# A change to a kernel

A Trainium2 kernel in Tile for eight cores. Each change is traced through the code before it is run; then its result is given, and at the end why.

## The inputs

From the reference program:

~~~python
D_MODEL = 1024
BATCH = 1
SEQ = 512
DEPTH = 1
HEAD_DIM = 64
ATTN_WIDTH = D_MODEL // 2
N_ATTN_HEADS = ATTN_WIDTH // HEAD_DIM
N_KV_HEADS = 2
KV_WIDTH = N_KV_HEADS * HEAD_DIM
WINDOW = 128
BLOCK = 128
ROPE_THETA = 500000.0
ROTARY_DIM = HEAD_DIM // 4
POOL_WINDOWS = (2, 4, 8, 16)
N_POOL_GROUPS = len(POOL_WINDOWS)
POOL_WIDTH = D_MODEL // 2
POOL_GROUP_WIDTH = POOL_WIDTH // N_POOL_GROUPS
MIX_WIDTH = ATTN_WIDTH + POOL_WIDTH
IN_WIDTH = ATTN_WIDTH + 2 * KV_WIDTH + POOL_WIDTH
D_FF = 2816
EPS = 1e-6
kernel_name = 'hybrid_window_gqa_multiscale_pool_macaron'
_drawn_inputs = setup_float32
def setup_float32(seed: int = 0) -> dict:
    key = jax.random.key(0)
    ks = jax.random.split(key, 18)
    f32 = jnp.float32
    L = DEPTH
    def nrm(k, shape, scale):
        return jax.random.normal(k, shape, f32) * scale
    def gain(k, shape, s=0.05):
        return 1.0 + s * jax.random.normal(k, shape, f32)
    return {
        'x': nrm(ks[0], (BATCH, SEQ, D_MODEL), 1.0),
        'ffn1_norm': gain(ks[1], (L, D_MODEL)),
        'ffn1_w_gate': nrm(ks[2], (L, D_MODEL, D_FF), D_MODEL ** -0.5),
        'ffn1_w_up': nrm(ks[3], (L, D_MODEL, D_FF), D_MODEL ** -0.5),
        'ffn1_w_down': nrm(ks[4], (L, D_FF, D_MODEL), D_FF ** -0.5),
        'mix_norm': gain(ks[5], (L, D_MODEL)),
        'w_in': nrm(ks[6], (L, D_MODEL, IN_WIDTH), D_MODEL ** -0.5),
        'sink_logits': nrm(ks[7], (L, N_ATTN_HEADS), 0.5),
        'pool_w': nrm(ks[8], (L, N_POOL_GROUPS, POOL_GROUP_WIDTH, POOL_GROUP_WIDTH), POOL_GROUP_WIDTH ** -0.5),
        'pool_scale': gain(ks[9], (L, POOL_WIDTH), 0.1),
        'w_out': nrm(ks[10], (L, MIX_WIDTH, D_MODEL), MIX_WIDTH ** -0.5),
        'ffn2_norm': gain(ks[11], (L, D_MODEL)),
        'ffn2_w_gate': nrm(ks[12], (L, D_MODEL, D_FF), D_MODEL ** -0.5),
        'ffn2_w_up': nrm(ks[13], (L, D_MODEL, D_FF), D_MODEL ** -0.5),
        'ffn2_w_down': nrm(ks[14], (L, D_FF, D_MODEL), D_FF ** -0.5),
        'final_norm': gain(ks[15], (D_MODEL,)),
    }
def setup_float32(seed=0):
    import zlib
    import numpy as np
    out = dict(_drawn_inputs(seed))
    spreads = {}
    factors = {'sink_logits': 64.0, 'ffn2_norm': 3.277}
    for name, (base, spread) in spreads.items():
        noise = np.random.default_rng([zlib.crc32(name.encode()), seed]).standard_normal(out[name].shape)
        drawn = base * np.exp(spread * noise) if base else spread * noise
        out[name] = jnp.asarray(drawn.astype(out[name].dtype))
    for name, factor in factors.items():
        out[name] = (out[name] * factor).astype(out[name].dtype)
    return out
def setup_inputs():
    return {k: jnp.asarray(v).astype(jnp.bfloat16) for k, v in setup_float32(0).items()}
~~~

## The kernel

This version passes the check below. Parts that the changes do not touch are left out, as marked.

~~~python
import ml_dtypes
import numpy as np
import concourse.bass as bass
from concourse import mybir
from concourse.masks import make_identity
from concourse.replica_groups import get_cc_xor_peer_info
BF = mybir.dt.bfloat16
F32 = mybir.dt.float32
ACT = mybir.ActivationFunctionType
ALU = mybir.AluOpType
AX = mybir.AxisListType
GROUPS = [list(range(8))]
S, D, FS, EPS = 512, 1024, 352, 1e-6
KT = D // 128
MS = (0, 2, 1)
Y1C = [(0, 4), (4, 2), (6, 2)]
Y2C = [(0, 16), (16, 16), (32, 16), (48, 16)]
X2C = [(0,), (4, 5, 6, 7), (1, 2, 3)]
WINS = (2, 4, 8, 16)
def input_shard_spec():
    t = ("core_a", "core_b", "hbm")
    spec = {}
    for f in ("ffn1", "ffn2"):
        spec[f + "_w_gate"] = (None, None, t)
        spec[f + "_w_up"] = (None, None, t)
        spec[f + "_w_down"] = (None, t, None)
    return spec
def _tables():
    pos = np.arange(S, dtype=np.float64)
    inv = 500000.0 ** (-np.arange(0, 16, 2, dtype=np.float64) / 16)
    ang = pos[:, None] * inv[None, :]
    cos = np.ones((64, S))
    sin = np.zeros((64, S))
    for i in range(16):
        cos[i] = np.cos(ang[:, i % 8])
        sin[i] = np.sin(ang[:, i % 8])
    cos = np.concatenate([cos, cos], 0)
    sin = np.concatenate([sin, sin], 0)
    rope = np.stack([cos, sin, cos / 8, sin / 8], 1)
    rope = rope.reshape(128, 4, 8, 64).transpose(2, 0, 1, 3).astype(np.float32)
    perm = np.zeros((128, 128), np.float32)
    for b in (0, 64):
        for i in range(8):
            perm[b + i + 8, b + i] = -1.0
            perm[b + i, b + i + 8] = 1.0
    mask = np.zeros((8, 128, 320), np.float32)
    band = np.zeros((8, 64, 4, 64), np.float32)
    halo = np.zeros((8, 8, 8, 2, 4, 64), np.float32)
    for r in range(8):
        q = r * 64 + np.arange(128) % 64
        k = (r - 2) * 64 + np.arange(320)
        ok = (np.abs(q[:, None] - k[None, :]) <= 128) & (k >= 0)[None, :] & (k < S)[None, :]
        mask[r] = np.where(ok, 0.0, -1e30)
        for gi, w in enumerate(WINS):
            h = w // 2
            for t in range(64):
                tg = r * 64 + t
                row = np.zeros(S)
                for lo, hi in ((tg - h, tg + h - 1), (tg - h + 1, tg + h)):
                    a, b = max(lo, 0), min(hi + 1, S)
                    row[a:b] += 0.5 / (b - a)
                row[tg] -= 1.0
                band[r, :, gi, t] = row[r * 64:r * 64 + 64]
                if r > 0:
                    halo[r, r - 1, :, 1, gi, t] = row[r * 64 - 8:r * 64]
                if r < 7:
                    halo[r, r + 1, :, 0, gi, t] = row[r * 64 + 64:r * 64 + 72]
    band = band.reshape(8, 64, 2, 2, 64).transpose(0, 2, 1, 3, 4).reshape(8, 128, 2, 64)
    halo = halo.reshape(8, 64, 2, 2, 2, 64).transpose(0, 3, 1, 2, 4, 5).reshape(8, 128, 2, 2, 64)
    b16 = ml_dtypes.bfloat16
    sel = (np.arange(8)[:, None] % 4 == np.arange(4)[None, :]).astype(np.float32)
    return rope, perm.astype(b16), mask.astype(b16), band.astype(b16), halo.astype(b16), sel
def kernel(tc, ins, outs):
    nc = tc.nc
    out = outs[0]
    rope_d, perm_d, mask_d, band_d, halo_d, sel_d = (nc.inline_tensor(a, name=n) for a, n in zip(_tables(), ("t_rope", "t_perm", "t_mask", "t_band", "t_halo", "t_sel")))
    ET = mybir.EngineType
    with tc.sbuf_pool(name="sb", bufs=1) as sb, tc.psum_pool(name="ps", bufs=1) as ps:
        def T(shape, dt, name, tag=None):
            return sb.tile(shape, dt, name=name, tag=tag or name)
        def B(i, shape, name, dt=F32):
            return ps.tile(shape, dt, name=name, tag=f"b{i}")
        x_tok = T([128, 4, D], BF, "x_tok")
        ident = T([128, 128], BF, "ident")
        grow_a = T([8, 128], BF, "grow_a")
        grow_b = T([24, 128], BF, "grow_b")
        wg = {f: T([128, KT, 384], BF, f + "g", "wg") for f in ("ffn1",)}
        wu = {f: T([128, KT, FS], BF, f + "u", "wu") for f in ("ffn1",)}
        wd = {f: T([128, 3, D], BF, f + "d") for f in ("ffn1", "ffn2")}
        x_own = T([64, D], BF, "x_own")
        w_in = T([128, KT, 1280], BF, "w_in")
        w_out = T([128, KT, D], BF, "w_out")
        rope = T([128, 4, 64], F32, "rope")
        mask1 = T([128, 320], BF, "mask1")
        mask = T([128, 4, 321], BF, "mask")
        band = T([128, 2, 64], BF, "band")
        halo = T([128, 2, 2, 64], BF, "halo")
        perm = T([128, 128], BF, "perm")
        sink = T([1, 8], BF, "sink")
        pool_w = T([128, 4, 128], BF, "pool_w")
        pool_s = T([128, 512], BF, "pool_s")
        ones = T([128, 128], BF, "ones")
        eps_t = T([128, 1], F32, "eps_t")
        halfI = T([128, 128], BF, "halfI")
        gf1 = T([128, KT], F32, "gf1")
        gfb = T([128, 24], F32, "gfb")
        kT_all = T([128, 12, 64], BF, "kT_all")
        V2 = T([128, 12, 128], BF, "V2")
        Vw = T([128, 3, 128], BF, "Vw")
        pc_h = [[T([128, 256], BF, f"pc_h{b}{e}") for e in range(2)] for b in range(2)]
        one_f = T([1, 1], F32, "one_f")
        sel = T([8, 4], F32, "sel")
        rz = T([128, 4, 128], BF, "rz")
        qbd = T([128, 4, 128], BF, "qbd")
        y1_dst = [T([128, 8, n, 64], BF, f"y1d{c}") for c, (_, n) in enumerate(Y1C)]
        x2_dst = [T([128, 8, len(c), 64], BF, f"x2d{i}") for i, c in enumerate(X2C)]
        r2_dst = T([128, 8, 64], F32, "r2_dst")
        y2_dst = [T([128, 8, 8, n], BF, f"y2d{c}") for c, (_, n) in enumerate(Y2C)]
        o_dst = [T([128, D], BF, f"o_dst{c}") for c in range(len(Y2C))]
        shared = [t[:] for t in (*y1_dst, *x2_dst, r2_dst, *y2_dst, kT_all, V2, *pc_h[0], *pc_h[1], *o_dst)]
        warm = T([128, 512], BF, "warm")
        def load(dst, src, after=None):
            d = nc.sync.dma_start(out=dst, in_=src)
            if after is not None:
                tc.add_manual_dep(d.ins, after.ins.name, mybir.DependencyInfo(mybir.DependencyClass.Sync, mybir.DependencyReason.DATA), reason="keeps the DMA queues free for the exchange")
            return d
        def wview(n):
            return ins[n][0].rearrange("(k p) f -> p k f", p=128)
        def load_gu(f, k0, k1, after=None):
            load(wg[f][:, k0:k1, 0:FS], wview(f + "_w_gate")[:, k0:k1], after)
            load(wu[f][:, k0:k1], wview(f + "_w_up")[:, k0:k1], after)
        def load_d(f, after=None):
            d_v = ins[f + "_w_down"][0]
            load(wd[f][:, 0:2], d_v[0:256].rearrange("(k p) d -> p k d", p=128), after)
            load(wd[f][0:64, 2], d_v[256:320], after)
            load(wd[f][96:128, 2], d_v[320:352], after)
        def pack_u(f, k0, k1):
            nc.gpsimd.tensor_copy(wg[f][:, k0:k1, FS:384], wu[f][:, k0:k1, 320:FS])
        def rstd(ps_ap, out_ap, tmp_ap):
            nc.scalar.activation(tmp_ap, ps_ap, ACT.Ln, bias=eps_t[0:ps_ap.shape[0]], scale=1.0 / D)
            return nc.scalar.activation(out_ap, tmp_ap, ACT.Exp, scale=-0.5)
        def mm(o, l, r, start=False, stop=False):
            return nc.tensor.matmul(o, lhsT=l, rhs=r, start=start, stop=stop)
        nc.vector.memset(warm[:], 0.0)
# ... lines 145 to 154 left out
        with tc.collective(replica_groups=GROUPS, shared_outs=shared, sems=24) as cc, tc.manual_schedule(engines={ET.PE, ET.Activation, ET.DVE, ET.Pool, ET.SP}):
            nsem = iter(cc.sems)
            def mo(o, l, r, start=False, stop=False):
                return nc.tensor.matmul(o, lhsT=l, rhs=r, start=start, stop=stop, skip_group_check=True)
            def exchange(dst, src, tile=None, **kw):
                s = next(nsem)
                inc = cc.remote_dma_broadcast_einops(dst, src, remote_sem=s, **kw)
                cc.wait_inc(s, inc, acquire=[dst if tile is None else tile[:]])
                return cc.last_trigger
            def heat(bank, n, name):
                w = B(bank, [128, 512], name)
                for i in range(n):
                    mm(w[:], warm[:, 0:128], warm[:], True, True)
            nc.scalar.dma_start(out=grow_a[:], in_=ins["ffn1_norm"][0].rearrange("(k p) -> k p", p=128))
            nc.scalar.dma_start(out=sel[:], in_=sel_d[:, :])
            for i, n in enumerate(("mix_norm", "ffn2_norm")):
                nc.scalar.dma_start(out=grow_b[8 * i:8 * i + 8], in_=ins[n][0].rearrange("(k p) -> k p", p=128))
            nc.scalar.dma_start(out=grow_b[16:24], in_=ins["final_norm"][:].rearrange("(k p) -> k p", p=128))
            nc.scalar.dma_start(out=sink[:], in_=ins["sink_logits"][:, :])
            nc.scalar.preload_act_table_set("natural_log_exp_and_others")
            xv = ins["x"][0].rearrange("(t p) d -> p t d", p=128)
            load(x_tok[:, 0], xv[:, 0])
            load(x_tok[:, 1], xv[:, 1])
            load_gu("ffn1", 0, 2)
            for t in (2, 3):
                load(x_tok[:, t], xv[:, t])
            for k in (2, 4, 6):
                load_gu("ffn1", k, k + 2)
            load_d("ffn1")
            wi_v = wview("w_in")
            load(w_in[:, :, 512:768], wi_v[:, :, 512:768])
            pid_sp = nc.sync.partition_id()
            load(x_own[:], ins["x"][0, bass.ds(pid_sp * 64, 64), :])
            load(mask1[:], mask_d[bass.ds(pid_sp, 1)].rearrange("o p c -> p (o c)"))
            load(w_in[:, 0:4, 768:1280], wi_v[:, 0:4, 768:1280])
            load(w_in[:, 0:4, 0:512], wi_v[:, 0:4, 0:512])
            load(w_in[:, 4:8, 768:1280], wi_v[:, 4:8, 768:1280])
            load(w_in[:, 4:8, 0:512], wi_v[:, 4:8, 0:512])
# ... lines 193 to 198 left out
            load(w_out[:, 4], wview("w_out")[:, 4])
            hT = T([128, 3, S], BF, "hT")
            for a in (rz[:].rearrange("p t c -> p (t c)"), Vw[64:128, 2], hT[64:96, 2]):
                nc.vector.memset(a.bitcast(F32), 0.0)
            P = [T([128, 384], BF, f"P{j}") for j in range(4)]
            h3gs = [T([128, KT, n], BF, f"h3g{c}") for c, (_, n) in enumerate(Y2C)]
            sq3s = [T([128, KT, 32], BF, f"sq3{c}") for c, (_, n) in enumerate(Y2C)]
            xT = T([128, KT, S], BF, "xT")
            ss = T([128, 4], F32, "ss")
            lt = T([128, 4], F32, "lt")
            rs = T([128, 4], F32, "rs")
            def trans(t):
                xa = B(5, [128, 2, 128], f"xa{t}", BF)
                xb = B(6 + t % 2, [128, 6, 128], f"xb{t}", BF)
                for k in range(KT):
                    nc.tensor.transpose(xa[:, k] if k < 2 else xb[:, k - 2], x_tok[:, t, k * 128:(k + 1) * 128], ident[:])
                tk = slice(t * 128, t * 128 + 128)
                for k0, k1, p in ((0, 2, xa), (2, 8, xb)):
                    nc.vector.tensor_mul(xT[:, k0:k1, tk], p[:], gf1[:, k0:k1].unsqueeze(2).to_broadcast([128, k1 - k0, 128]))
                junk = T([128, D], BF, f"junk{t}", "junk")
                nc.scalar.activation(junk[:], x_tok[:, t], ACT.Square, accum_out=ss[:, t:t + 1])
            def gu_mm(f, i, k, rhs, cols=slice(0, S), start=False, stop=False):
                w, o = ((wg, 0), (wg, 128), (wg, 256), (wu, 0), (wu, 128))[i]
                mm(accs[i][:, cols], w[f][:, k, o:o + 128], rhs(0, S), start=start, stop=stop)
            def half_mm(f, h, k, rhs, start, stop):
                nc.tensor.matmul(uB[64 * h:64 * h + 64], lhsT=wu[f][:, k, 256:320], rhs=rhs, start=start, stop=stop, tile_position=(0, 64 * h))
# ... lines 225 to 235 left out
            accs = [B(m, [128, S], f"gu{m}") for m in range(5)]
            pack_u("ffn1", 0, 2)
            for k in (2, 4, 6):
                pack_u("ffn1", k, k + 2)
            pid_pool = nc.gpsimd.partition_id()
            nc.gpsimd.memset(qbd[:], 0.0)
            for j in range(4):
                nc.gpsimd.memset(P[j][:, 320:384], 0.0)
            for f in ("ffn1", "ffn2"):
                nc.gpsimd.memset(wd[f][64:96, 2], 0.0)
            trans(1)
# ... lines 247 to 249 left out
            trans(3)
            rstd(ss[:], rs[:], lt[:])
            nc.scalar.preload_act_table_set("silu_and_others")
            nc.scalar.mul(halfI[:], ident[:], 0.5)
            rhl = T([128, 8], BF, "rhl")
            nc.vector.tensor_copy(rhl[:, 0:4], rs[:])
            nc.vector.tensor_sub(rhl[:, 4:8], rs[:], rhl[:, 0:4])
            def xk1(k):
                return lambda lo, hi: xT[:, k, lo:hi]
            def gu_k(f, k, xk, start=False):
                for i in range(5):
                    gu_mm(f, i, k, xk(k), start=start)
            def finish(f, i, ks, xk):
                for k in ks:
                    if i < 5:
                        gu_mm(f, i, k, xk(k), stop=k == ks[-1])
                    else:
                        for h in range(2):
                            half_mm(f, h, k, xk(k)(256 * h, 256 * h + 256), k == ks[0], k == ks[-1])
# ... lines 269 to 279 left out
            def silu2(rb):
                gs = T([128, S], F32, "gs2")
                nc.vector.tensor_mul(gs[0:96], accs[2][0:96], rb[0:96])
                sx = T([128, 256], BF, "sgX")
                sy = T([128, S], BF, "sgY")
                for h in range(2):
                    nc.scalar.activation(sx[64 * h:64 * h + 64], gs[0:64, 256 * h:256 * h + 256], ACT.Silu)
                nc.scalar.activation(sy[96:128], gs[64:96], ACT.Silu)
                return sx, sy
            def silu(m, rb):
                gs = T([128, S], F32, f"gs{m}")
                nc.vector.tensor_mul(gs[:], accs[m][:], rb)
                sg = T([128, S], BF, f"sg{m}")
                nc.scalar.activation(sg[:], gs[:], ACT.Silu)
                return sg
            def up_mul(m, sg):
                nc.vector.tensor_mul(hT[:, m], accs[3 + m][:], sg[:])
            def up_mul2(sx, sy):
                nc.vector.tensor_mul(hT[96:128, 2], accs[2][96:128], sy[96:128])
                for h in range(2):
                    hs = slice(64 * h, 64 * h + 64)
                    nc.vector.tensor_mul(hT[0:64, 2, 256 * h:256 * h + 256], uB[hs], sx[hs])
# ... lines 302 to 305 left out
            rb1 = T([128, S], F32, "rb1")
            nc.scalar.copy(rb1[:], rbp[:])
            s2 = silu2(rb1[:])
            finish("ffn1", 0, K1, xk1)
            sg0 = silu(0, rb1[:])
            gpb = B(7, [128, 24], "gpb", BF)
            nc.tensor.transpose(gpb[:], grow_b[:], ident[0:24, 0:24])
            nc.scalar.copy(gfb[:], gpb[:])
            skp = B(6, [128, 8], "skp")
            mm(skp[:], ones[0:1, :], sink[:], True, True)
            nc.scalar.copy(mask[0:64, :, 320], skp[0:64, 0:4])
            nc.scalar.copy(mask[64:128, :, 320], skp[64:128, 4:8])
            finish("ffn1", 1, K1, xk1)
            sg1 = silu(1, rb1[:])
            uB = B(5, [128, 256], "uB")
            finish("ffn1", 5, range(KT), xk1)
            up_mul2(*s2)
            finish("ffn1", 3, K1, xk1)
            up_mul(0, sg0)
            for j in range(4):
                nc.gpsimd.tensor_copy(mask[:, j, 0:320], mask1[:])
            finish("ffn1", 4, K1, xk1)
            up_mul(1, sg1)
            nc.scalar.preload_act_table_set("natural_log_exp_and_others")
            yb = (6, 7, 0, 1, 2, 3, 0, 1)
            ys = {}
            def down1(d, ms):
                if d not in ys:
                    ys[d] = B(yb[d], [128, S], f"y{d}")
                for m in ms:
                    mm(ys[d][:], wd["ffn1"][:, m, d * 128:(d + 1) * 128], hT[:, m], start=m == 0, stop=m == 1)
            def down1_halves(d):
                o = [B(i, [128, S // 2], f"y{d}{i}") for i in (1, 4)]
                for h in range(2):
                    for m in MS:
                        mm(o[h][:], wd["ffn1"][:, m, d * 128:(d + 1) * 128], hT[:, m, 256 * h:256 * h + 256], start=m == 0, stop=m == 1)
                return [y[:].rearrange("p (s t) -> p s t", s=4) for y in o]
            gate = {}
            rv = rb1[:].rearrange("p (s t) -> p s t", s=8)
            for c, (d0, nd) in enumerate(Y1C):
                src = T([128, 8, nd, 64], BF, f"y1s{c}", "x_tok" if c == 0 else f"y1s{c}")
                if c == 0:
                    down1(0, (0, 2))
                    down1(1, (0, 2))
                    down1(0, (1,))
                    down1(1, (1,))
                for d in range(d0, d0 + nd):
                    if d == 7:
                        y7 = down1_halves(7)
                        nc.vector.tensor_mul(src[:, 0:4, d - d0], y7[0], rv[:, 0:4])
                        gate[c] = nc.vector.tensor_mul(src[:, 4:8, d - d0], y7[1], rv[:, 4:8])
                        continue
                    if d > 1:
                        down1(d, MS)
                    yv = ys[d][:].rearrange("p (s t) -> p s t", s=8)
                    gate[c] = gate[f"y{d}"] = nc.vector.tensor_mul(src[:, :, d - d0], yv, rv)
                exchange(y1_dst[c][:], src[:], rearrange="R p S a t -> S p R a t")
            op = [B(6, [128, 4, 64], "opA"), B(7, [128, 4, 64], "opB")]
            for e in range(KT):
                mo(op[e // 4][:, e % 4], x_own[:, e * 128:(e + 1) * 128], ident[0:64, 0:64], start=e % 4 == 0)
            load(w_out[:, 5], wview("w_out")[:, 5], gate["y4"])
            for k in (6, 7):
                load(w_out[:, k], wview("w_out")[:, k], gate[2])
            def load_wo(j, e, after):
                load(w_out[64 * e:64 * e + 64, j:j + 2], ins["w_out"][0, 256 * e + 64 * j:256 * e + 64 * j + 128].rearrange("(j h) d -> h j d", h=64), after)
            load_wo(0, 0, gate[2])
            load_wo(0, 1, gate[2])
# ... lines 373 to 381 left out
            def h1_sum(c):
                d0, nd = Y1C[c]
                ds = slice(d0, d0 + nd)
                a = op[d0 // 4][:, d0 % 4:d0 % 4 + nd]
                for r in range(8):
                    mo(a, halfI[:], y1_dst[c][:, r], stop=r == 7)
                nc.vector.tensor_mul(xg[:, ds], a, gfb[:, ds].unsqueeze(2).to_broadcast([128, nd, 64]))
                nc.scalar.activation(sq[:, ds], a, ACT.Square)
            def k_mm(c):
                for k in range(Y1C[c][0], sum(Y1C[c])):
                    mm(kp[:], w_in[:, k, 512:640], xg[:, k], start=k == 0, stop=k == KT - 1)
            def st_mm(c):
                for k in range(Y1C[c][0], sum(Y1C[c])):
                    mm(stp[:], ones[:], sq[:, k], start=k == 0, stop=k == KT - 1)
            def p_mm(ks):
                for k in ks:
                    for b in range(2):
                        nc.tensor.matmul(pp[64 * b:64 * b + 64], lhsT=xg[:, k], rhs=w_in[:, k, 768 + 256 * b:1024 + 256 * b], start=k == 0, stop=k == KT - 1, tile_position=(0, 64 * b))
            def q_mm(ks):
                for k in ks:
                    for j in range(4):
                        mm(qp[:, j], w_in[:, k, j * 128:(j + 1) * 128], xg[:, k], start=k == 0 and j == 0, stop=k == KT - 1 and j == 3)
# ... lines 404 to 437 left out
            JO = (0, 2, 1, 3)
            sp = [None] * 4
            def masked(j):
                sp[j] = B((2, 4, 5, 0)[j], [128, 321], f"sp{j}")
                mm(sp[j][:], ident[:], mask[:, j], start=True)
            def score(j):
                mm(sp[j][:, 0:320].rearrange("p (a b) -> p a b", a=5), qbd[:, j], kT_all[:, bass.ds(pid_pe, 5)], stop=True)
# ... lines 445 to 478 left out
            PT = [T([128, 3, 128], BF, f"PT{j}") for j in range(4)]
            def smax(j):
                nc.vector.tensor_reduce(nm[j][:], sp[j][:], axis=AX.X, op=ALU.max, negate=True)
                nc.scalar.activation(P[j][:, 0:321], sp[j][:], ACT.Exp, bias=nm[j][:], accum_out=dn[j][:])
            def recip(j):
                nc.vector.reciprocal(dn[j][:], dn[j][:])
            def norm(j):
                nc.vector.tensor_scalar(P[j][:, 0:320], P[j][:, 0:320], dn[j][:], None, ALU.mult)
# ... lines 487 to 505 left out
            def av(g):
                nc.vector.tensor_copy(aT[0:64, g::2], ap[g][0:64, :, 0:64])
                nc.scalar.copy(aT[64:128, g::2], ap[g][64:128, :, 64:128])
            def proj(k, ds):
                r = pT[:, k - 4] if k >= 4 else aT[:, k]
                for d in ds:
                    mo(op[d // 4][:, d % 4], w_out[:, k, d * 128:(d + 1) * 128], r, stop=k == 3)
# ... lines 513 to 567 left out
            sq2 = T([128, KT, 64], BF, "sq2")
            def g2(d0, nd):
                return gfb[:, 8 + d0:8 + d0 + nd].unsqueeze(2).to_broadcast([128, nd, 64])
            def x2x(i):
                gate["x2"] = exchange(x2_dst[i][:], x2s[i][:], repeat="R p a t -> S p R a t")
# ... lines 573 to 584 left out
            def xk2(k):
                return lambda lo, hi: x2_dst[x2k[k][0]][:, lo // 64:hi // 64, x2k[k][1]]
            for i in range(5):
                gu_mm("ffn2", i, 0, xk2(0), start=True)
            st2 = B(5, [128, 64], "st2")
            for i, k in enumerate((4, 5, 6, 7, 0, 1, 2, 3)):
                mm(st2[:], ones[:], sq2[:, k], start=i == 0, stop=i == 7)
            rb2 = T([128, 64], F32, "rb2")
            gate["rb2"] = rstd(st2[:], rb2[:], lb[:, 0:64])
            h2hi = T([128, KT, 64], BF, "h2hi")
            h2lo = T([128, KT, 64], BF, "h2lo")
            for h in range(2):
                hs = slice(4 * h, 4 * h + 4)
                nc.scalar.copy(h2hi[:, hs], op[h][:])
                nc.vector.tensor_sub(h2lo[:, hs], op[h][:], h2hi[:, hs])
            nc.scalar.preload_act_table_set("silu_and_others")
            exchange(r2_dst[:], rb2[:], repeat="R p t -> S p R t")
            load_d("ffn2", gate["rb2"])
            for k in (6, 2):
                pack_u("ffn2", k, k + 2)
            for i in range(5):
                gu_mm("ffn2", i, 4, xk2(4))
            gu_k("ffn2", 5, xk2)
            r2 = r2_dst[:].rearrange("p r t -> p (r t)")
            K2 = (6, 7, 1, 2, 3)
            finish("ffn2", 2, K2, xk2)
            s2 = silu2(r2)
            finish("ffn2", 0, K2, xk2)
            sg0 = silu(0, r2)
            finish("ffn2", 1, K2, xk2)
            sg1 = silu(1, r2)
            uB = B(5, [128, 256], "uB2")
            finish("ffn2", 5, (0, 4, 5, *K2), xk2)
            up_mul2(*s2)
            finish("ffn2", 3, K2, xk2)
            up_mul(0, sg0)
            finish("ffn2", 4, K2, xk2)
            up_mul(1, sg1)
            nc.scalar.preload_act_table_set("natural_log_exp_and_others")
            hv = hT[:].rearrange("p m (s t) -> p m s t", s=8)
            y2s = [T([128, 8, 8, n], BF, f"y2s{c}") for c, (_, n) in enumerate(Y2C)]
            yz = {}
            def down2(c, e, ms):
                t0, nt = Y2C[c]
                if (c, e) not in yz:
                    yz[c, e] = B((4 * c + e) % 6, [128, 2, 8 * nt], f"z{c}{e}")
                for m in ms:
                    for i in range(2):
                        d = 2 * e + i
                        mm(yz[c, e][:, i], wd["ffn2"][:, m, d * 128:(d + 1) * 128], hv[:, m, :, t0:t0 + nt], start=m == 0 and i == 0, stop=m == 1 and i == 1)
            def zevac(c, e):
                t0, nt = Y2C[c]
                nc.vector.tensor_mul(y2s[c][:, :, 2 * e:2 * e + 2], yz[c, e][:].rearrange("p a (s t) -> p s a t", s=8), r2_dst[:, :, t0:t0 + nt].unsqueeze(2).to_broadcast([128, 8, 2, nt]))
            def fsum(c):
                t0, nt = Y2C[c]
                a = B((6, 7, 4, 5)[c], [128, KT, nt], f"h3{c}")
                for r, w in enumerate((h2hi, h2lo)):
                    mm(a[:], ident[:], w[:, :, t0:t0 + nt], start=r == 0)
                for r in range(8):
                    mm(a[:], halfI[:], y2_dst[c][:, r], stop=r == 7)
                nc.scalar.activation(sq3s[c][:].rearrange("p k (e t) -> p k e t", t=nt), a[:].unsqueeze(2).to_broadcast([128, KT, 32 // nt, nt]), ACT.Square)
                nc.vector.tensor_mul(h3gs[c][:], a[:], gfb[:, 16:24].unsqueeze(2).to_broadcast([128, KT, nt]))
            pf = {}
            rc3 = {}
            osr = {}
            def fstat(c):
                st3 = B(2 * (c % 2), [128, 1], f"st3{c}")
                for i in range(4):
                    for k in range(KT):
                        nc.tensor.matmul(st3[32 * i:32 * i + 32], lhsT=sq3s[c][:, k], rhs=ones[:, 0:1], start=k == 0, stop=k == KT - 1, tile_position=(0, 32 * i))
                rc3[c] = T([128, 1], F32, f"rc3{c}")
                lc3 = T([128, 1], F32, f"lc3{c}")
                rstd(st3[:], rc3[c][:], lc3[:])
                pf[c] = B(2 * (c % 2) + 1, [128, 128], f"pf{c}", BF)
                nc.tensor.transpose(pf[c][:], h3gs[c][:].rearrange("p k t -> p (k t)"), ident[:])
            def fout(c):
                nt = Y2C[c][1]
                osr[c] = T([128, 128], BF, f"osr{c}")
                nc.vector.tensor_scalar(osr[c][:], pf[c][:], rc3[c][:], None, ALU.mult)
            for c in range(len(Y2C)):
                if c == 0:
                    for e in range(4):
                        down2(0, e, (0, 2))
                for e in range(4):
                    down2(c, e, (1,) if c == 0 else MS)
                    zevac(c, e)
                exchange(y2_dst[c][:], y2s[c][:], rearrange="R p S a t -> S p R a t")
            fsum(0)
            fsum(1)
            fstat(0)
            fsum(2)
            fout(0)
            fsum(3)
            fstat(1)
            fout(1)
            fstat(2)
            fout(2)
            fstat(3)
            fout(3)
            got = [next(nsem) for _ in Y2C]
            for arm in tc.SwitchCoreId([ET.Pool]):
                rank = arm.logical % 8
                root = get_cc_xor_peer_info(arm.logical, rank, node_id_4=arm.node_id_4)
                bits = [1 << b for b in range(16) if root.peer_dma_mask >> b & 1]
                for c, (t0, nt) in enumerate(Y2C):
                    cc.remote_dma_fused([bass.RemoteDMATransfer(
                        dma_engine_mask=sum(bits[k::8]),
                        srcs=[osr[c][k * nt:k * nt + nt]],
                        dsts=[bass.Dst(o_dst[c][rank * nt:rank * nt + nt, k * 128:k * 128 + 128], rid=root.peer_routing_id, pnc=root.peer_pid, write_sem=got[c].sem)],
                        alu_op=bass.HOSTGEN_ALU_COPY) for k in range(KT)])
                if rank == 0:
                    inc = sum(get_cc_xor_peer_info(arm.logical + r, r, node_id_4=arm.node_id_4).peer_dma_mask.bit_count() for r in range(8))
                    for c in range(len(Y2C)):
                        cc.wait_inc(got[c], inc, acquire=[o_dst[c][:]])
        with tc.If(pid_sp == 0):
            for c, (t0, nt) in enumerate(Y2C):
                nc.sync.dma_start(out=out[0].rearrange("(r t) d -> r t d", t=64)[:, t0:t0 + nt], in_=o_dst[c][:])
~~~

## The check

Each version is built for the chip and then run in the instruction-level simulator with its race detector on. The run must end, and the outputs must be finite and agree with the reference within bounds. A version can fail by a data race, a semaphore race, a deadlock, NaN or inf, wrong values, a read of memory that it has not written, or a refusal by the build. The simulator fills memory that was never written with NaN and refuses most reads of bytes that still belong to an earlier tile. Tile gives a tile its slot at its first write; tiles of one tag take their slots in the order in which the code first writes them, while other ready work may be reordered; a deadlock over slots is found when the kernel is built.

## Change 1, to the kernel above

~~~diff
--- before.py
+++ after.py
@@ -14,7 +14,6 @@
 KT = D // 128
 MS = (0, 2, 1)
 Y1C = [(0, 4), (4, 2), (6, 2)]
-Y2C = [(0, 16), (16, 16), (32, 16), (48, 16)]
 X2C = [(0,), (4, 5, 6, 7), (1, 2, 3)]
 WINS = (2, 4, 8, 16)
 def input_shard_spec():
@@ -68,12 +67,14 @@
     band = band.reshape(8, 64, 2, 2, 64).transpose(0, 2, 1, 3, 4).reshape(8, 128, 2, 64)
     halo = halo.reshape(8, 64, 2, 2, 2, 64).transpose(0, 3, 1, 2, 4, 5).reshape(8, 128, 2, 2, 64)
     b16 = ml_dtypes.bfloat16
-    sel = (np.arange(8)[:, None] % 4 == np.arange(4)[None, :]).astype(np.float32)
-    return rope, perm.astype(b16), mask.astype(b16), band.astype(b16), halo.astype(b16), sel
+    p = np.arange(128)
+    half = 0.5 * (p[:, None] % 16 == np.arange(32)[None, :])
+    quad = (p[:, None] % 32 == p[None, :] % 32).astype(np.float32)
+    return rope, perm.astype(b16), mask.astype(b16), band.astype(b16), halo.astype(b16), half.astype(b16), quad
 def kernel(tc, ins, outs):
     nc = tc.nc
     out = outs[0]
-    rope_d, perm_d, mask_d, band_d, halo_d, sel_d = (nc.inline_tensor(a, name=n) for a, n in zip(_tables(), ("t_rope", "t_perm", "t_mask", "t_band", "t_halo", "t_sel")))
+    rope_d, perm_d, mask_d, band_d, halo_d, half_d, quad_d = (nc.inline_tensor(a, name=n) for a, n in zip(_tables(), ("t_rope", "t_perm", "t_mask", "t_band", "t_halo", "t_half", "t_quad")))
     ET = mybir.EngineType
     with tc.sbuf_pool(name="sb", bufs=1) as sb, tc.psum_pool(name="ps", bufs=1) as ps:
         def T(shape, dt, name, tag=None):
@@ -83,7 +84,7 @@
         x_tok = T([128, 4, D], BF, "x_tok")
         ident = T([128, 128], BF, "ident")
         grow_a = T([8, 128], BF, "grow_a")
-        grow_b = T([24, 128], BF, "grow_b")
+        grow_b = T([16, 128], BF, "grow_b")
         wg = {f: T([128, KT, 384], BF, f + "g", "wg") for f in ("ffn1",)}
         wu = {f: T([128, KT, FS], BF, f + "u", "wu") for f in ("ffn1",)}
         wd = {f: T([128, 3, D], BF, f + "d") for f in ("ffn1", "ffn2")}
@@ -101,22 +102,24 @@
         pool_s = T([128, 512], BF, "pool_s")
         ones = T([128, 128], BF, "ones")
         eps_t = T([128, 1], F32, "eps_t")
-        halfI = T([128, 128], BF, "halfI")
+        half = T([128, 32], BF, "half")
+        quad = T([128, 128], F32, "quad")
+        gq = T([128, 256], BF, "gq")
         gf1 = T([128, KT], F32, "gf1")
-        gfb = T([128, 24], F32, "gfb")
+        gfb = T([128, 16], F32, "gfb")
         kT_all = T([128, 12, 64], BF, "kT_all")
         V2 = T([128, 12, 128], BF, "V2")
         Vw = T([128, 3, 128], BF, "Vw")
         pc_h = [[T([128, 256], BF, f"pc_h{b}{e}") for e in range(2)] for b in range(2)]
         one_f = T([1, 1], F32, "one_f")
-        sel = T([8, 4], F32, "sel")
+        sel = T([8, 4], BF, "sel")
         rz = T([128, 4, 128], BF, "rz")
         qbd = T([128, 4, 128], BF, "qbd")
-        y1_dst = [T([128, 8, n, 64], BF, f"y1d{c}") for c, (_, n) in enumerate(Y1C)]
+        y1_dst = [T([128, 4, n * 128], BF, f"y1d{c}") for c, (_, n) in enumerate(Y1C)]
         x2_dst = [T([128, 8, len(c), 64], BF, f"x2d{i}") for i, c in enumerate(X2C)]
         r2_dst = T([128, 8, 64], F32, "r2_dst")
-        y2_dst = [T([128, 8, 8, n], BF, f"y2d{c}") for c, (_, n) in enumerate(Y2C)]
-        o_dst = [T([128, D], BF, f"o_dst{c}") for c in range(len(Y2C))]
+        y2_dst = [T([128, D], BF, f"y2d{c}") for c in range(4)]
+        o_dst = [T([128, D], BF, f"o_dst{c}") for c in range(4)]
         shared = [t[:] for t in (*y1_dst, *x2_dst, r2_dst, *y2_dst, kT_all, V2, *pc_h[0], *pc_h[1], *o_dst)]
         warm = T([128, 512], BF, "warm")
         def load(dst, src, after=None):
@@ -166,11 +169,6 @@
                 for i in range(n):
                     mm(w[:], warm[:, 0:128], warm[:], True, True)
             nc.scalar.dma_start(out=grow_a[:], in_=ins["ffn1_norm"][0].rearrange("(k p) -> k p", p=128))
-            nc.scalar.dma_start(out=sel[:], in_=sel_d[:, :])
-            for i, n in enumerate(("mix_norm", "ffn2_norm")):
-                nc.scalar.dma_start(out=grow_b[8 * i:8 * i + 8], in_=ins[n][0].rearrange("(k p) -> k p", p=128))
-            nc.scalar.dma_start(out=grow_b[16:24], in_=ins["final_norm"][:].rearrange("(k p) -> k p", p=128))
-            nc.scalar.dma_start(out=sink[:], in_=ins["sink_logits"][:, :])
             nc.scalar.preload_act_table_set("natural_log_exp_and_others")
             xv = ins["x"][0].rearrange("(t p) d -> p t d", p=128)
             load(x_tok[:, 0], xv[:, 0])
@@ -183,6 +181,10 @@
             load_d("ffn1")
             wi_v = wview("w_in")
             load(w_in[:, :, 512:768], wi_v[:, :, 512:768])
+            for i, n in enumerate(("mix_norm", "ffn2_norm")):
+                load(grow_b[8 * i:8 * i + 8], ins[n][0].rearrange("(k p) -> k p", p=128))
+            load(sink[:], ins["sink_logits"][:, :])
+            load(half[:], half_d[:, :])
             pid_sp = nc.sync.partition_id()
             load(x_own[:], ins["x"][0, bass.ds(pid_sp * 64, 64), :])
             load(mask1[:], mask_d[bass.ds(pid_sp, 1)].rearrange("o p c -> p (o c)"))
@@ -201,8 +203,6 @@
             for a in (rz[:].rearrange("p t c -> p (t c)"), Vw[64:128, 2], hT[64:96, 2]):
                 nc.vector.memset(a.bitcast(F32), 0.0)
             P = [T([128, 384], BF, f"P{j}") for j in range(4)]
-            h3gs = [T([128, KT, n], BF, f"h3g{c}") for c, (_, n) in enumerate(Y2C)]
-            sq3s = [T([128, KT, 32], BF, f"sq3{c}") for c, (_, n) in enumerate(Y2C)]
             xT = T([128, KT, S], BF, "xT")
             ss = T([128, 4], F32, "ss")
             lt = T([128, 4], F32, "lt")
@@ -237,6 +237,7 @@
             pack_u("ffn1", 0, 2)
             for k in (2, 4, 6):
                 pack_u("ffn1", k, k + 2)
+            nc.gpsimd.tensor_add(sel[:], ident[0:8, 0:4], ident[0:8, 4:8])
             pid_pool = nc.gpsimd.partition_id()
             nc.gpsimd.memset(qbd[:], 0.0)
             for j in range(4):
@@ -250,7 +251,6 @@
             trans(3)
             rstd(ss[:], rs[:], lt[:])
             nc.scalar.preload_act_table_set("silu_and_others")
-            nc.scalar.mul(halfI[:], ident[:], 0.5)
             rhl = T([128, 8], BF, "rhl")
             nc.vector.tensor_copy(rhl[:, 0:4], rs[:])
             nc.vector.tensor_sub(rhl[:, 4:8], rs[:], rhl[:, 0:4])
@@ -308,8 +308,8 @@
             s2 = silu2(rb1[:])
             finish("ffn1", 0, K1, xk1)
             sg0 = silu(0, rb1[:])
-            gpb = B(7, [128, 24], "gpb", BF)
-            nc.tensor.transpose(gpb[:], grow_b[:], ident[0:24, 0:24])
+            gpb = B(7, [128, 16], "gpb", BF)
+            nc.tensor.transpose(gpb[:], grow_b[:], ident[0:16, 0:16])
             nc.scalar.copy(gfb[:], gpb[:])
             skp = B(6, [128, 8], "skp")
             mm(skp[:], ones[0:1, :], sink[:], True, True)
@@ -317,6 +317,15 @@
             nc.scalar.copy(mask[64:128, :, 320], skp[64:128, 4:8])
             finish("ffn1", 1, K1, xk1)
             sg1 = silu(1, rb1[:])
+            def columns(row, bank, name):
+                p = B(bank, [128, 4], name + "p")
+                rv = row.rearrange("p (s c t) -> p c s t", s=8, c=4)
+                for c in range(4):
+                    mm(p[:, c:c + 1], rv[0:1, c], one_f[:], start=c == 0, stop=c == 3)
+                col = T([128, 4], F32, name)
+                nc.vector.tensor_copy(col[:], p[:])
+                return col
+            rc1 = columns(rb1[:], 6, "rc1")
             uB = B(5, [128, 256], "uB")
             finish("ffn1", 5, range(KT), xk1)
             up_mul2(*s2)
@@ -327,43 +336,31 @@
             finish("ffn1", 4, K1, xk1)
             up_mul(1, sg1)
             nc.scalar.preload_act_table_set("natural_log_exp_and_others")
-            yb = (6, 7, 0, 1, 2, 3, 0, 1)
-            ys = {}
-            def down1(d, ms):
-                if d not in ys:
-                    ys[d] = B(yb[d], [128, S], f"y{d}")
+            hv = hT[:].rearrange("p m (s c t) -> p m c s t", s=8, c=4)
+            def down_mm(f, o, c, ds, ms):
                 for m in ms:
-                    mm(ys[d][:], wd["ffn1"][:, m, d * 128:(d + 1) * 128], hT[:, m], start=m == 0, stop=m == 1)
-            def down1_halves(d):
-                o = [B(i, [128, S // 2], f"y{d}{i}") for i in (1, 4)]
-                for h in range(2):
-                    for m in MS:
-                        mm(o[h][:], wd["ffn1"][:, m, d * 128:(d + 1) * 128], hT[:, m, 256 * h:256 * h + 256], start=m == 0, stop=m == 1)
-                return [y[:].rearrange("p (s t) -> p s t", s=4) for y in o]
+                    mm(o[:], hv[:, m, c], wd[f][:, m, ds], start=m == 0, stop=m == 1)
+            def evac(dst, src, col, on_act):
+                if on_act:
+                    return nc.scalar.activation(dst, src, ACT.Copy, scale=col)
+                return nc.vector.tensor_scalar(dst, src, col, None, ALU.mult)
             gate = {}
-            rv = rb1[:].rearrange("p (s t) -> p s t", s=8)
-            for c, (d0, nd) in enumerate(Y1C):
-                src = T([128, 8, nd, 64], BF, f"y1s{c}", "x_tok" if c == 0 else f"y1s{c}")
-                if c == 0:
-                    down1(0, (0, 2))
-                    down1(1, (0, 2))
-                    down1(0, (1,))
-                    down1(1, (1,))
-                for d in range(d0, d0 + nd):
-                    if d == 7:
-                        y7 = down1_halves(7)
-                        nc.vector.tensor_mul(src[:, 0:4, d - d0], y7[0], rv[:, 0:4])
-                        gate[c] = nc.vector.tensor_mul(src[:, 4:8, d - d0], y7[1], rv[:, 4:8])
-                        continue
-                    if d > 1:
-                        down1(d, MS)
-                    yv = ys[d][:].rearrange("p (s t) -> p s t", s=8)
-                    gate[c] = gate[f"y{d}"] = nc.vector.tensor_mul(src[:, :, d - d0], yv, rv)
-                exchange(y1_dst[c][:], src[:], rearrange="R p S a t -> S p R a t")
+            yb = iter((6, 7, 0, 2, 3, 5, 1, 4, 0, 2, 3, 5))
+            for i, (d0, nd) in enumerate(Y1C):
+                src = T([128, 4, nd * 128], BF, f"y1s{i}", "x_tok" if i == 0 else f"y1s{i}")
+                ds = slice(d0 * 128, (d0 + nd) * 128)
+                yt = [B(next(yb), [128, nd * 128], f"y{i}{c}") for c in range(4)]
+                if i == 0:
+                    for c in range(2):
+                        down_mm("ffn1", yt[c], c, ds, (0, 2))
+                for c in range(4):
+                    down_mm("ffn1", yt[c], c, ds, (1,) if i == 0 and c < 2 else MS)
+                    gate[i] = gate[f"y{i}{c}"] = evac(src[:, c], yt[c][:], rc1[:, c:c + 1], c % 2 == 0)
+                exchange(y1_dst[i][:], src[:], rearrange="R (S t) c f -> S (R t) c f")
             op = [B(6, [128, 4, 64], "opA"), B(7, [128, 4, 64], "opB")]
             for e in range(KT):
                 mo(op[e // 4][:, e % 4], x_own[:, e * 128:(e + 1) * 128], ident[0:64, 0:64], start=e % 4 == 0)
-            load(w_out[:, 5], wview("w_out")[:, 5], gate["y4"])
+            load(w_out[:, 5], wview("w_out")[:, 5], gate["y10"])
             for k in (6, 7):
                 load(w_out[:, k], wview("w_out")[:, k], gate[2])
             def load_wo(j, e, after):
@@ -383,8 +380,9 @@
                 d0, nd = Y1C[c]
                 ds = slice(d0, d0 + nd)
                 a = op[d0 // 4][:, d0 % 4:d0 % 4 + nd]
-                for r in range(8):
-                    mo(a, halfI[:], y1_dst[c][:, r], stop=r == 7)
+                for d in range(nd):
+                    for t in range(4):
+                        mo(op[d0 // 4][:, d0 % 4 + d, 16 * t:16 * t + 16], y1_dst[c][:, t, 128 * d:128 * d + 128], half[:, 0:16], stop=d == nd - 1 and t == 3)
                 nc.vector.tensor_mul(xg[:, ds], a, gfb[:, ds].unsqueeze(2).to_broadcast([128, nd, 64]))
                 nc.scalar.activation(sq[:, ds], a, ACT.Square)
             def k_mm(c):
@@ -591,15 +589,20 @@
                 mm(st2[:], ones[:], sq2[:, k], start=i == 0, stop=i == 7)
             rb2 = T([128, 64], F32, "rb2")
             gate["rb2"] = rstd(st2[:], rb2[:], lb[:, 0:64])
-            h2hi = T([128, KT, 64], BF, "h2hi")
-            h2lo = T([128, KT, 64], BF, "h2lo")
+            h2hi = T([128, KT, 80], BF, "h2hi")
+            h2lo = T([128, KT, 80], BF, "h2lo")
+            for t in (h2hi, h2lo):
+                nc.gpsimd.memset(t[:, :, 64:80], 0.0)
             for h in range(2):
                 hs = slice(4 * h, 4 * h + 4)
-                nc.scalar.copy(h2hi[:, hs], op[h][:])
-                nc.vector.tensor_sub(h2lo[:, hs], op[h][:], h2hi[:, hs])
+                nc.scalar.copy(h2hi[:, hs, 0:64], op[h][:])
+                nc.vector.tensor_sub(h2lo[:, hs, 0:64], op[h][:], h2hi[:, hs, 0:64])
             nc.scalar.preload_act_table_set("silu_and_others")
             exchange(r2_dst[:], rb2[:], repeat="R p t -> S p R t")
             load_d("ffn2", gate["rb2"])
+            load(quad[:], quad_d[:, :], gate["rb2"])
+            for q in range(4):
+                load(gq[32 * q:32 * q + 32], ins["final_norm"][256 * q:256 * q + 256].unsqueeze(0).to_broadcast([32, 256]), gate["rb2"])
             for k in (6, 2):
                 pack_u("ffn2", k, k + 2)
             for i in range(5):
@@ -613,89 +616,95 @@
             sg0 = silu(0, r2)
             finish("ffn2", 1, K2, xk2)
             sg1 = silu(1, r2)
+            F = [B(i, [128, 256], f"F{c}") for c, i in enumerate((6, 7))]
+            def f_mm(c, i, l, r, **kw):
+                nc.tensor.matmul(F[c][32 * i:32 * i + 32, kw.pop("cols", slice(0, 256))], lhsT=l, rhs=r, tile_position=(0, 32 * i), **kw)
+            def f_h2(c):
+                for w in (h2hi, h2lo):
+                    for e in range(2):
+                        for q in range(4):
+                            f_mm(c, q, w[:, 2 * q + e, 16 * c:16 * c + 32], ident[:], cols=slice(128 * e, 128 * e + 128), start=w is h2hi and e == 0, stop=False)
             uB = B(5, [128, 256], "uB2")
+            f_h2(0)
+            f_h2(1)
             finish("ffn2", 5, (0, 4, 5, *K2), xk2)
             up_mul2(*s2)
             finish("ffn2", 3, K2, xk2)
             up_mul(0, sg0)
             finish("ffn2", 4, K2, xk2)
+            rc2 = columns(r2, 2, "rc2")
             up_mul(1, sg1)
             nc.scalar.preload_act_table_set("natural_log_exp_and_others")
-            hv = hT[:].rearrange("p m (s t) -> p m s t", s=8)
-            y2s = [T([128, 8, 8, n], BF, f"y2s{c}") for c, (_, n) in enumerate(Y2C)]
-            yz = {}
-            def down2(c, e, ms):
-                t0, nt = Y2C[c]
-                if (c, e) not in yz:
-                    yz[c, e] = B((4 * c + e) % 6, [128, 2, 8 * nt], f"z{c}{e}")
-                for m in ms:
-                    for i in range(2):
-                        d = 2 * e + i
-                        mm(yz[c, e][:, i], wd["ffn2"][:, m, d * 128:(d + 1) * 128], hv[:, m, :, t0:t0 + nt], start=m == 0 and i == 0, stop=m == 1 and i == 1)
-            def zevac(c, e):
-                t0, nt = Y2C[c]
-                nc.vector.tensor_mul(y2s[c][:, :, 2 * e:2 * e + 2], yz[c, e][:].rearrange("p a (s t) -> p s a t", s=8), r2_dst[:, :, t0:t0 + nt].unsqueeze(2).to_broadcast([128, 8, 2, nt]))
-            def fsum(c):
-                t0, nt = Y2C[c]
-                a = B((6, 7, 4, 5)[c], [128, KT, nt], f"h3{c}")
-                for r, w in enumerate((h2hi, h2lo)):
-                    mm(a[:], ident[:], w[:, :, t0:t0 + nt], start=r == 0)
-                for r in range(8):
-                    mm(a[:], halfI[:], y2_dst[c][:, r], stop=r == 7)
-                nc.scalar.activation(sq3s[c][:].rearrange("p k (e t) -> p k e t", t=nt), a[:].unsqueeze(2).to_broadcast([128, KT, 32 // nt, nt]), ACT.Square)
-                nc.vector.tensor_mul(h3gs[c][:], a[:], gfb[:, 16:24].unsqueeze(2).to_broadcast([128, KT, nt]))
-            pf = {}
-            rc3 = {}
-            osr = {}
-            def fstat(c):
-                st3 = B(2 * (c % 2), [128, 1], f"st3{c}")
-                for i in range(4):
-                    for k in range(KT):
-                        nc.tensor.matmul(st3[32 * i:32 * i + 32], lhsT=sq3s[c][:, k], rhs=ones[:, 0:1], start=k == 0, stop=k == KT - 1, tile_position=(0, 32 * i))
-                rc3[c] = T([128, 1], F32, f"rc3{c}")
+            y2s = [T([128, D], BF, f"y2s{c}") for c in range(4)]
+            osr = [T([128, 256], BF, f"osr{c}") for c in range(4)]
+            H = (slice(0, 512), slice(512, D))
+            def zevac(c, z, ds, on_act):
+                evac(y2s[c][:, ds], z[:], rc2[:, c:c + 1], on_act)
+            def a2a(c):
+                exchange(y2_dst[c][:], y2s[c][:], rearrange="R (S t) f -> S (R t) f")
+            def f_y(c):
+                for q in range(4):
+                    f_mm(c, q, half[:], y2_dst[c][:, 256 * q:256 * q + 256], start=False, stop=True)
+                sq3 = T([128, 256], BF, f"sq3{c}")
+                ss3 = T([128, 1], F32, f"ss3{c}")
+                nc.scalar.activation(sq3[:], F[c][:], ACT.Square, accum_out=ss3[:])
+                return ss3
+            def f_out(c, ss3, bank):
+                st3 = B(bank, [128, 1], f"st3{c}")
+                mm(st3[:], quad[:], ss3[:], True, True)
+                rc3 = T([128, 1], F32, f"rc3{c}")
                 lc3 = T([128, 1], F32, f"lc3{c}")
-                rstd(st3[:], rc3[c][:], lc3[:])
-                pf[c] = B(2 * (c % 2) + 1, [128, 128], f"pf{c}", BF)
-                nc.tensor.transpose(pf[c][:], h3gs[c][:].rearrange("p k t -> p (k t)"), ident[:])
-            def fout(c):
-                nt = Y2C[c][1]
-                osr[c] = T([128, 128], BF, f"osr{c}")
-                nc.vector.tensor_scalar(osr[c][:], pf[c][:], rc3[c][:], None, ALU.mult)
-            for c in range(len(Y2C)):
-                if c == 0:
-                    for e in range(4):
-                        down2(0, e, (0, 2))
-                for e in range(4):
-                    down2(c, e, (1,) if c == 0 else MS)
-                    zevac(c, e)
-                exchange(y2_dst[c][:], y2s[c][:], rearrange="R p S a t -> S p R a t")
-            fsum(0)
-            fsum(1)
-            fstat(0)
-            fsum(2)
-            fout(0)
-            fsum(3)
-            fstat(1)
-            fout(1)
-            fstat(2)
-            fout(2)
-            fstat(3)
-            fout(3)
-            got = [next(nsem) for _ in Y2C]
+                rstd(st3[:], rc3[:], lc3[:])
+                nc.vector.scalar_tensor_tensor(osr[c][:], F[c][:], rc3[:], gq[:], op0=ALU.mult, op1=ALU.mult)
+            z = {(c, h): B(i, [128, 512], f"z{c}{h}") for (c, h), i in (((0, 0), 0), ((0, 1), 2))}
+            for h in range(2):
+                down_mm("ffn2", z[0, h], 0, H[h], (0, 2))
+            for h in range(2):
+                down_mm("ffn2", z[0, h], 0, H[h], (1,))
+                zevac(0, z[0, h], H[h], h == 0)
+            a2a(0)
+            for c, banks in ((1, (3, 5)), (2, (1, 4))):
+                for h in range(2):
+                    z[c, h] = B(banks[h], [128, 512], f"z{c}{h}")
+                    down_mm("ffn2", z[c, h], c, H[h], MS)
+                    zevac(c, z[c, h], H[h], h == 0)
+                a2a(c)
+            z30 = B(0, [128, 512], "z30")
+            down_mm("ffn2", z30, 3, H[0], MS)
+            zevac(3, z30, H[0], True)
+            F += [B(3, [128, 256], "F2"), B(5, [128, 256], "F3")]
+            ss3 = [None] * 4
+            z31 = [B(i, [128, 256], f"z31{i}") for i in (2, 1)]
+            for i in range(2):
+                ds = slice(512 + 256 * i, 768 + 256 * i)
+                down_mm("ffn2", z31[i], 3, ds, MS)
+                zevac(3, z31[i], ds, i == 0)
+            a2a(3)
+            ss3[0] = f_y(0)
+            f_h2(2)
+            f_h2(3)
+            f_out(0, ss3[0], 4)
+            ss3[1] = f_y(1)
+            f_out(1, ss3[1], 1)
+            ss3[2] = f_y(2)
+            f_out(2, ss3[2], 4)
+            ss3[3] = f_y(3)
+            f_out(3, ss3[3], 1)
+            got = [next(nsem) for _ in range(4)]
             for arm in tc.SwitchCoreId([ET.Pool]):
                 rank = arm.logical % 8
                 root = get_cc_xor_peer_info(arm.logical, rank, node_id_4=arm.node_id_4)
                 bits = [1 << b for b in range(16) if root.peer_dma_mask >> b & 1]
-                for c, (t0, nt) in enumerate(Y2C):
+                for c in range(4):
                     cc.remote_dma_fused([bass.RemoteDMATransfer(
-                        dma_engine_mask=sum(bits[k::8]),
-                        srcs=[osr[c][k * nt:k * nt + nt]],
-                        dsts=[bass.Dst(o_dst[c][rank * nt:rank * nt + nt, k * 128:k * 128 + 128], rid=root.peer_routing_id, pnc=root.peer_pid, write_sem=got[c].sem)],
-                        alu_op=bass.HOSTGEN_ALU_COPY) for k in range(KT)])
+                        dma_engine_mask=sum(bits[q::4]),
+                        srcs=[osr[c][32 * q:32 * q + 16]],
+                        dsts=[bass.Dst(o_dst[c][rank * 16:rank * 16 + 16, 256 * q:256 * q + 256], rid=root.peer_routing_id, pnc=root.peer_pid, write_sem=got[c].sem)],
+                        alu_op=bass.HOSTGEN_ALU_COPY) for q in range(4)])
                 if rank == 0:
                     inc = sum(get_cc_xor_peer_info(arm.logical + r, r, node_id_4=arm.node_id_4).peer_dma_mask.bit_count() for r in range(8))
-                    for c in range(len(Y2C)):
+                    for c in range(4):
                         cc.wait_inc(got[c], inc, acquire=[o_dst[c][:]])
         with tc.If(pid_sp == 0):
-            for c, (t0, nt) in enumerate(Y2C):
-                nc.sync.dma_start(out=out[0].rearrange("(r t) d -> r t d", t=64)[:, t0:t0 + nt], in_=o_dst[c][:])
+            for c in range(4):
+                nc.sync.dma_start(out=out[0].rearrange("(r t) d -> r t d", t=64)[:, 16 * c:16 * c + 16], in_=o_dst[c][:])
~~~

### Trace

1. Hunks in order.
 - `Y2C` is removed; the chunk count 4 and width 16 become literals.
 - `_tables` drops `sel` and adds `half` [128,32] and `quad` [128,128] fp32.
 - `grow_b` shrinks to 16 rows and `gfb` to 16 columns. `halfI` goes; `half`, `quad`, `gq` come; `sel` becomes bf16.
 - `y1_dst`, `y2_dst` become token-major.
 - The scalar-queue loads of `grow_b` and `sink` move to `load`. `sel` is now a Pool add.
 - `columns` makes `rc1` (bank 6) and `rc2` (bank 2).
 - FFN1 down runs as `down_mm` over banks 6,7,0,2 / 3,5,1,4 / 0,2,3,5, with evacuation on ACT and DVE.
 - `h1_sum` uses `half`. `h2hi`/`h2lo` widen to 80.
 - FFN2: `F` on banks 6,7,3,5; `z` tiles on 0,2,3,5,1,4,0,2,1; `st3` on 4,1.
 - The final send has four transfers per chunk.

2. `sel`: `ident[0:8, 0:4] + ident[0:8, 4:8]` gives 1 at (i,j) when i==j or i==j+4, which equals `i % 4 == j` for i in 0..7. The values are exact in bf16. Both Pool inputs are SBUF, start at partition 0, and come from the identity. Its consumer is in the left-out lines, so the effect of the dtype there cannot be read; by the Trainium skill's Vector engine page a scalar operand may itself be bf16.

3. Gains: `grow_b` is filled at rows 0:8 and 8:16 by `load`, the transpose uses `ident[0:16, 0:16]`, and readers take `gfb[:, ds]` and `gfb[:, 8 + d0:...]`, at most column 15. The old 16:24 reader was in `fsum`, which is removed. The moved loads carry no `after`, so nothing on SP waits for PE before them. `half` and `sink` are loaded there too, before `h1_sum` and `skp`.

4. `columns`: `rv = row.rearrange("p (s c t) -> p c s t", s=8, c=4)` gives t=16. `rv[0:1, c]` is [1,8,16], 128 stationary columns, against `one_f` [1,1]: out row (s,t) = rb[64s+16c+t]. Columns 1..3 use start=False after column 0's start; their bits were cleared and they overwrite. `one_f` existed already; its writer is left out. Bank 6 held `skp`, whose two ACT reads come earlier. For `rc2`, bank 2 held `gu2`, last read in `up_mul2`, already queued on DVE. No cycle: that DVE work depends on no later PE work.

5. FFN1 down: is the layout consistent? `hv[:, m, c]` is [128,8,16], so output partition is 16s+t for token 64s+16c+t, matching `rc1[:, c]`. Width is 4·128=512 fp32 for i=0, one bank, and 256 for i=1,2. For i=0, c=0,1, m=0 and 2 run first with start at m=0, then m=1 with stop; c=2,3 run 0,2,1. The rows `hT[64:96, 2]` and `wd[f][64:96, 2]` are zeroed. A stationary operand with two free dims (64-element then unit step) needs only start and step/count pairs, the form given on the SBUF page of the Trainium skill.

6. Banks in FFN1: b6 goes rc1p, y00, opA; b7 gpb, y01, opB; b0 gu0, y02, y20; b2 gu2, y03, y21; b3 gu3, y10, y22; b5 uB, y11, y23; b1 gu1, y12; b4 gu4, y13. `gu4` is read by `up_mul(1)`, queued before any evacuation. Each later tile's first write follows the earlier tile's last read in code order. ACT and DVE evacuate different banks, since each chunk has its own. No conflict.

7. `evac` on ACT is `activation(dst, src, ACT.Copy, scale=col)`. A per-partition pointer scale is an operand the engine has, and Copy is in every table set. No bias is passed. DVE's form has one PSUM input and a [128,1] scalar.

8. Exchange "R (S t) c f -> S (R t) c f": source partition 16S+t goes to destination partition 16R+t. Sizes are 8·16=128 on both sides. The destination is a declared shared tile and `exchange` acquires `dst`. How the helper lowers a split partition axis is not printed; dim 0 still steps by single rows.

9. `h1_sum`: lhsT `y1_dst[c][:, t, 128d:128d+128]` is (R,token) by feature, rhs `half[:, 0:16]` holds 0.5 at p%16==j. Out is [feature, token 16t+j], summed over R. First trip for c=0: `op[0][:, 0, 0:16]`; middle c=1,d=1,t=2: `op[1][:, 1, 32:48]`; last c=2,d=1,t=3: `op[1][:, 3, 48:64]`. It adds to `x_own`'s transpose, whose start was per op bank and whose bits are set for all columns.

10. `h2hi` columns 64:80: does c=3 read unwritten bytes? Its slice is 48:80; Pool memsets 64:80 in both tiles and ACT/DVE write 0:64. All are covered.

11. `f_h2` bits: order is w, e, q. For h2hi, e=0, each quadrant q starts, clearing that bank × quadrant. Then e=1 at columns 128:256 finds clear bits and overwrites; h2lo accumulates. Starts in quadrant 1 leave quadrant 0 alone, since the zero region is bank × quadrant on the PSUM page of the Trainium skill. `kw.pop("cols", ...)` is evaluated in the first positional argument, before `**kw` expands, so `cols` does not reach matmul. Feature (2q+e)·128 = 256q+128e matches the column slice.

12. `f_y`: lhsT `half[:]` is 32 wide, columns 16..31 zero; rhs is `y2_dst[c][:, 256q:256q+256]`. Rows 32q+0..15 gain half the sum over R, rows 16..31 gain zero over finite neighbours' h2. Start=False lands on set bits. Does anything write banks 6 or 7 between `f_h2(0)` and `f_y(0)`? The other tiles between use 5,2,0,3,1,4. No tile other than `F0` and `F1` does. Banks 6/7 were `op`, and PE's wait is for the copies feeding h2hi/h2lo, which precede.

13. Tail banks: b0 gu0, z00, z30; b2 rc2p, z01, z31; b3 gu3, z10, F2; b5 uB2, z11, F3; b1 gu1, z20, z31, st31, st33; b4 gu4, z21, st30, st32. `F2`/`F3` are first written in `f_h2(2)`/`(3)`, after z10/z11 were evacuated and before `f_y(2)`. `st33` needs `rstd` of st31 finished, an earlier ACT instruction. Nothing circular.

14. Statistics: `ss3` sums 256 squares per partition in fp32; `quad` adds rows equal mod 32, giving all 1024 features in every quadrant. `rstd` scales by 1/D. `gq[32q:32q+32]` holds final_norm[256q:256q+256]. `scalar_tensor_tensor` takes F from PSUM and `gq` from SBUF: one PSUM tensor input, legal. `quad` and `gq` loads wait only on `gate["rb2"]`.

15. Send: rows 32q..32q+15 of `osr[c]`, 256 columns, go to `o_dst[c][16·rank.., 256q..]`. q=0..3 cover 1024 columns. `bits[q::4]` partitions the same mask, so the total of `inc` is unchanged. Semaphore draws are still three for y1, four for y2 and four for `got`. Output rows 64r+16c+t match.

16. SBUF: y1/y2 tiles keep their bytes. Growth is mainly half 64, quad 512, gq 512, h2 512, osr 1024, sq3 2048, against halfI 256, h3g 1024 and sq3s 2048 removed: under 2 KiB net.

17. Nothing found fails. The riskiest new access is the partial accumulation in `F`, held open across the whole FFN2 down phase; `F = [B(i, [128, 256], f"F{c}") for c, i in enumerate((6, 7))]`, with no other tile on those banks afterwards, closes it. The helper's split partition axis and the unseen use of `sel` remain as residual doubt. The forecast is a pass.

Verdict before the run: it passes the check (chance of passing: 78 in 100).

### Result

The version was refused by the build.

~~~text
AssertionError: matmul: the stationary operand (lhsT) lowers to [[512, 1], [64, 8], [1, 16]], which must be a [K, M] pattern with exactly one free dimension (got 3 dims including the partition dim); slice or rearrange lhsT so its free dims merge (the compiler back end: "RHS AP can only have one free dimension")
~~~

## Trying a fix

The message refuses a stationary operand lowering to [[512, 1], [64, 8], [1, 16]]: one partition, then eight steps of 64 and sixteen of 1. That is `rv[0:1, c]` in `columns`, set off by `row.rearrange("p (s c t) -> p c s t", s=8, c=4)`; with t=16, runs of one chunk lie 64 tokens apart and cannot merge. Only one free dimension is allowed for these operands once their free dims merge. `hv[:, m, c]` in `down_mm` makes the same slip over 128 partitions, which step 5 wrongly accepts. Both operands need each chunk's 128 tokens adjacent, still in (s, t) order. Permuting where DVE writes `hT` serves both FFNs without another copy; the fp32 row needs one small copy, whose 2048 bytes fit the tag `gs2`, free after `silu2`.

~~~diff
--- before.py
+++ after.py
@@ -293,11 +293,14 @@
                 nc.scalar.activation(sg[:], gs[:], ACT.Silu)
                 return sg
+            hw = hT[:].rearrange("p m (c s t) -> p m s c t", c=4, s=8)
+            def tok(a, s=8):
+                return a.rearrange("p (s c t) -> p s c t", s=s, c=4)
             def up_mul(m, sg):
-                nc.vector.tensor_mul(hT[:, m], accs[3 + m][:], sg[:])
+                nc.vector.tensor_mul(hw[:, m], tok(accs[3 + m][:]), tok(sg[:]))
             def up_mul2(sx, sy):
-                nc.vector.tensor_mul(hT[96:128, 2], accs[2][96:128], sy[96:128])
+                nc.vector.tensor_mul(hw[96:128, 2], tok(accs[2][96:128]), tok(sy[96:128]))
                 for h in range(2):
                     hs = slice(64 * h, 64 * h + 64)
-                    nc.vector.tensor_mul(hT[0:64, 2, 256 * h:256 * h + 256], uB[hs], sx[hs])
+                    nc.vector.tensor_mul(hw[0:64, 2, 4 * h:4 * h + 4], tok(uB[hs], 4), tok(sx[hs], 4))
             K1 = (4, 5, 6, 7)
             finish("ffn1", 2, K1, xk1)
@@ -320,7 +323,8 @@
             def columns(row, bank, name):
                 p = B(bank, [128, 4], name + "p")
-                rv = row.rearrange("p (s c t) -> p c s t", s=8, c=4)
+                rp = T([1, 4, 128], F32, name + "r", "gs2")
+                nc.vector.tensor_copy(rp[:].rearrange("p c (s t) -> p s c t", s=8), tok(row[0:1]))
                 for c in range(4):
-                    mm(p[:, c:c + 1], rv[0:1, c], one_f[:], start=c == 0, stop=c == 3)
+                    mm(p[:, c:c + 1], rp[:, c], one_f[:], start=c == 0, stop=c == 3)
                 col = T([128, 4], F32, name)
                 nc.vector.tensor_copy(col[:], p[:])
@@ -337,5 +341,5 @@
             up_mul(1, sg1)
             nc.scalar.preload_act_table_set("natural_log_exp_and_others")
-            hv = hT[:].rearrange("p m (s c t) -> p m c s t", s=8, c=4)
+            hv = hT[:].rearrange("p m (c n) -> p m c n", c=4)
             def down_mm(f, o, c, ds, ms):
                 for m in ms:
~~~

Both refused forms become 128 adjacent elements, and row 16s+t still means token 64s+16c+t, so `rc1`, `rc2` and the exchanges agree. The DVE operands have three free dimensions, as the old `zevac` had. The row copies bring no space; tag `gs2` is used in the order FFN1, row, FFN2, row, without a cycle. The build stopped early, so a hidden fault may follow: `ACT.Copy` with a pointer scale, the split partition axis, or the open groups in `F`. Chance of passing: 66 in 100.

The patched version passed the check.

The run confirms the single-free-dimension repair and that all the edits together pass, though not on a chip, and not each hunk alone. It cures the fault and keeps the whole change; it gives up direct reads of the row, adding a DVE copy and a wait on `gs2`. "Both refused forms" overstates: the message refused only `rv[0:1, c]`. "Both operands need each chunk's 128 tokens adjacent" does too: one constant step would do.

## Why change 1 failed

The deciding rule, exactly one free dimension for this lhsT once its free dims merge, comes from the message. Before the change the kernel kept to it in FFN2 because its split view `hv[:, m, :, t0:t0 + nt]` was the moving operand, while the stationary slice of `wd` ran over 128 adjacent columns. No program was built, so a chip never met the refused operand.

On a chip. The build refuses this version, so no program exists and nothing reaches a chip.

The trace in hindsight. Step 5 went wrong: "A stationary operand with two free dims (64-element then unit step) needs only start and step/count pairs". It carried the SBUF page's general operand encoding over to lhsT, but without DoubleRow the build allows a matmul's stationary operand only one free dimension once its free dims merge. Step 4 met the operand that failed, wrote it as "[1,8,16], 128 stationary columns", and never asked whether 8 and 16 merge. The diff also shows `hT` moving from rhs to lhsT, a change of role that step 5 judged by that encoding alone.

Step 17's "Nothing found fails" rests on those two closures. The doubts it kept, the split partition axis and `sel`, did not fail: the patched version passed with both unchanged. The row order worked out in steps 4, 5, 9 and 15 also stayed as it was; only the place of the tokens within `hT` and the row copy changed.

To carry over. When a change makes a tensor the stationary operand of a matmul without DoubleRow, or selects its columns through a rearranged view, write out the step and count of each free dim and check that they merge into one; a layout the moving operand was given is no evidence for lhsT.
